# A change to a kernel

A Trainium2 kernel in Tile. Each change is traced through the code before it is run; then its result is given, and at the end why.

## The inputs

From the reference program:

~~~python
D_MODEL = 2048
BATCH = 1
SEQ = 256
DEPTH = 1
N_Q_HEADS = 16
N_KV_HEADS = 2
HEAD_DIM = 64
Q_PER_KV = N_Q_HEADS // N_KV_HEADS
WINDOW = 128
BLOCK = 128
ATTN_WIDTH = N_Q_HEADS * HEAD_DIM
KV_WIDTH = N_KV_HEADS * HEAD_DIM
SSM_GROUP = 16
SSM_GROUPS = 32
SSM_WIDTH = SSM_GROUP * SSM_GROUPS
SSM_STATE = 64
DT_MIN = 0.001
DT_MAX = 0.1
D_FF = 5632
CONV_WIDTH = 3
RMS_EPS = 1e-6
IN_COLS = ATTN_WIDTH + 2 * KV_WIDTH + SSM_WIDTH + 2 * D_MODEL
SPLIT_POINTS = (ATTN_WIDTH, ATTN_WIDTH + KV_WIDTH, ATTN_WIDTH + 2 * KV_WIDTH,
                ATTN_WIDTH + 2 * KV_WIDTH + SSM_WIDTH,
                ATTN_WIDTH + 2 * KV_WIDTH + SSM_WIDTH + D_MODEL)
NEG_BIG = -1e30
kernel_name = "hybrid_swa_s5_convffn_block"
~~~

The reference program's inputs, by name, type and shape:

~~~text
x: float32 [1, 256, 2048]
attn_norm_g: float32 [1, 2048]
w_in: float32 [1, 2048, 5888]
b_in: float32 [1, 5888]
attn_sinks: float32 [1, 16]
ssm_a_re: float32 [1, 32, 64]
ssm_a_im: float32 [1, 32, 64]
ssm_log_dt: float32 [1, 32]
ssm_b_re: float32 [1, 32, 64, 16]
ssm_b_im: float32 [1, 32, 64, 16]
ssm_c_re: float32 [1, 32, 16, 64]
ssm_c_im: float32 [1, 32, 16, 64]
ssm_d: float32 [1, 512]
w_glu: float32 [1, 512, 1024]
b_glu: float32 [1, 1024]
w_branch_attn: float32 [1, 1024, 2048]
w_branch_ssm: float32 [1, 512, 2048]
w_out: float32 [1, 2048, 2048]
ffn_norm_g: float32 [1, 2048]
w_up: float32 [1, 2048, 11264]
conv_w: float32 [1, 3, 5632]
conv_b: float32 [1, 5632]
w_down: float32 [1, 5632, 2048]
final_norm_g: float32 [2048]
~~~

## The kernel

This version passes the check below.

~~~python
import math
from contextlib import ExitStack
import concourse.bass as bass
import concourse.tile as tile
from concourse import mybir
from concourse._compat import with_exitstack
F32 = mybir.dt.float32
F32R = mybir.dt.float32r
I32 = mybir.dt.int32
AF = mybir.ActivationFunctionType
ALU = mybir.AluOpType
AX = mybir.AxisListType
P = 128
T = 256
NK = 16
D_MODEL = 2048
D_FF = 5632
NFF = D_FF // P
EPS = 1e-6
NJ = 16
LOOK = 5
TAIL = 3
WARM = 12
UNIT_NS = 2621.0
SLACK = 6300.0
G_COLS = {"ag": (0, 16), "fg": (16, 16), "fin": (32, 16)}
P_COLS = {}
_o = 0
for _n, _w in (("are", 16), ("aim", 16), ("ldt", 16), ("bin", 46), ("bglu", 8), ("d", 4), ("cb", 44), ("cw", 132),
               ("sink", 16)):
    P_COLS[_n] = (_o, _w)
    _o += _w
NPAR = _o
SLOPES = [2.0 ** (-8.0 * (h + 1) / 16.0) for h in range(16)]
LOG2E = 1.4426950408889634
MAGIC = 1.5 * 2.0 ** 23
def _pieces(v, n, bits):
    out = []
    for _ in range(n - 1):
        e = math.floor(math.log2(abs(v)))
        q = 2.0 ** (e - bits + 1)
        p = math.floor(v / q) * q
        out.append(p)
        v -= p
    out.append(v)
    return out
TWO_PI = _pieces(2.0 * math.pi, 5, 9)
LN2 = _pieces(math.log(2.0), 2, 14)
def _blocks():
    out = [("q0", NK, 4), ("kv", NK, 2), ("u", NK, 4), ("q1", NK, 4)]
    out += [(f"ga{c}", NK, 4) for c in range(4)]
    out += [(f"gs{c}", NK, 4) for c in range(4)]
    out += [(f"A{c}", 8, 4) for c in range(3)]
    out += [("glu0", 4, 4), ("glu1", 4, 4), ("A3", 8, 4)]
    out += [(f"S{c}", 4, 4) for c in range(4)]
    out += [(f"o{c}", NK, 4) for c in range(4)]
    out += [(f"up{c}", NK, 4) for c in range(22)]
    out += [(f"dn{c}", NFF, 4) for c in range(4)]
    return out
class Tally:
    ns = 0.0
def _free(ap):
    n = 1
    for d in ap.shape[1:]:
        n *= d
    return n
def dve_ns(name, a, k):
    o = k["out"] if "out" in k else a[0]
    n = _free(a[1]) if name == "tensor_reduce" else _free(o)
    rate = {"reciprocal": 6.3, "tensor_scalar": 0.53, "tensor_copy": 0.53, "memset": 0.3}.get(name, 1.042)
    return 70.0 + rate * n + (70.0 if n < 300 else 0.0)
def pe_ns(name, a, k):
    n = _free(a[0])
    return 2.5 + n * 0.4167 * (4 if name == "matmul" and a[1].dtype == F32 else 1)
class Counted:
    def __init__(self, engine, tally, cost):
        self._e, self._t, self._c = engine, tally, cost
    def __getattr__(self, name):
        fn = getattr(self._e, name)
        def call(*a, **k):
            self._t.ns += self._c(name, a, k)
            return fn(*a, **k)
        return call
@with_exitstack
def hybrid_block_kernel(
    ctx: ExitStack,
    tc: tile.TileContext,
    xT: bass.AP,
    xn: bass.AP,
    wst: bass.AP,
    gpar: bass.AP,
    par: bass.AP,
    cst: bass.AP,
    ssmb: bass.AP,
    ssmc: bass.AP,
    out: bass.AP,
):
    nc = tc.nc
    load_v, load_pe = Tally(), Tally()
    V, S, PE = Counted(nc.vector, load_v, dve_ns), nc.scalar, Counted(nc.tensor, load_pe, pe_ns)
    base = ctx.enter_context(tc.tile_pool(name="base", bufs=1))
    strm = ctx.enter_context(tc.tile_pool(name="strm", bufs=1))
    accp = ctx.enter_context(tc.tile_pool(name="accp", bufs=2, space=bass.MemoryType.PSUM))
    axp = ctx.enter_context(tc.tile_pool(name="axp", bufs=1, space=bass.MemoryType.PSUM))
    ctx.enter_context(tc.manual_schedule())
    def open_pool(name):
        cm = tc.tile_pool(name=name, bufs=1)
        return cm, cm.__enter__()
    def close_pool(cm):
        cm.__exit__(None, None, None)
    gp = base.tile([P, 48], F32, tag="gp", name="gp")
    pr = base.tile([P, NPAR], F32, tag="pr", name="pr")
    eps = base.tile([P, 1], F32, tag="eps", name="eps")
    ones = base.tile([P, P], F32, tag="ones", name="ones")
    ident = base.tile([P, P], F32, tag="ident", name="ident")
    rs = base.tile([P, T], F32, tag="rs", name="rs1")
    hb = base.tile([P, 40], F32, tag="hb", name="hb")
    Ah = base.tile([P, NK, T], F32R, tag="Ah", name="xgh")
    Al = base.tile([P, NK, T], F32R, tag="Al", name="xgl")
    mid_cm, mid = open_pool("mid")
    X = mid.tile([P, NK, T], F32, tag="tS", name="x_in")
    ath = mid.tile([P, 8, T], F32R, tag="ath", name="ath")
    atl = mid.tile([P, 8, T], F32R, tag="atl", name="atl")
    p1_cm, p1 = open_pool("p1")
    cs = p1.tile([P, 384], F32, tag="cs", name="cs")
    bT = p1.tile([P, 4, 2, P], F32, tag="bT", name="bT")
    cT = p1.tile([P, 2, NJ, 32], F32, tag="cT", name="cT")
    uY = p1.tile([P, 4, T], F32, tag="uY", name="uY")
    kvT = p1.tile([P, 2, T], F32, tag="kvT", name="kvT")
    vtok = p1.tile([P, 2, P], F32, tag="vtok", name="vtok")
    dist = cs
    def G(name, i):
        o = G_COLS[name][0]
        return gp[:, o + i : o + i + 1]
    def pcol(name, i=0, n=1):
        o = P_COLS[name][0]
        return pr[:, o + i : o + i + n]
    blocks = _blocks()
    units = []
    for name, K, m in blocks:
        kw = 1024 // (m * P)
        for k0 in range(0, K, kw):
            units.append((name, K, m, k0, kw))
    NU = len(units)
    raws = {}
    def load(u, parts=1):
        if u >= NU:
            return
        raws[u] = strm.tile([P, 1024], F32, tag="raw", name=f"raw{u}", bufs=4)
        n = 1024 // parts
        for i in range(parts):
            nc.sync.dma_start(raws[u][:, i * n : (i + 1) * n], wst[u, :, i * n : (i + 1) * n])
    prepped = {}
    def prep(i, parts=1):
        if i >= NU:
            return
        raw = raws.pop(i)
        hi = strm.tile([P, 1024], F32R, tag="whi", name=f"whi{i}", bufs=LOOK)
        lo = strm.tile([P, 1024], F32R, tag="wlo", name=f"wlo{i}", bufs=LOOK)
        n = 1024 // parts
        for j in range(parts):
            sl = slice(j * n, (j + 1) * n)
            S.copy(hi[:, sl], raw[:, sl])
            V.tensor_tensor(lo[:, sl], raw[:, sl], hi[:, sl].bitcast(F32), op=ALU.subtract)
        prepped[i] = (hi, lo)
        load(i + 4)
    def split(dh, dl, src):
        S.copy(dh, src)
        V.tensor_tensor(dl, src, dh.bitcast(F32), op=ALU.subtract)
    def bc(ap, n):
        return ap.unsqueeze(1).to_broadcast([P, n, ap.shape[-1]])
    def xg(k, gname):
        S.activation(Ah[:, k], X[:, k], AF.Identity, scale=G(gname, k))
        V.scalar_tensor_tensor(out=Al[:, k], in0=X[:, k], scalar=G(gname, k), in1=Ah[:, k].bitcast(F32),
                               op0=ALU.mult, op1=ALU.subtract)
    def rstd(ss, nm, v, y):
        S.activation(v, ss, AF.Identity, bias=eps, scale=1.0 / D_MODEL)
        S.activation(y, v, AF.Sqrt)
        V.reciprocal(y, y)
        V.tensor_tensor(nm, y, y, op=ALU.mult)
        V.scalar_tensor_tensor(out=nm, in0=nm, scalar=-0.5, in1=v, op0=ALU.mult, op1=ALU.mult)
        V.scalar_tensor_tensor(out=y, in0=nm, scalar=1.5, in1=y, op0=ALU.add, op1=ALU.mult)
    def fold(sq):
        V.tensor_tensor(sq[:, 0:2], sq[:, 0:2], sq[:, 2:4], op=ALU.add)
        V.tensor_tensor(sq[:, 0], sq[:, 0], sq[:, 1], op=ALU.add)
    V.memset(ones, 1.0)
    V.memset(eps, EPS)
    S.activation(hb[:, 0:1], eps, AF.Identity)
    nc.sync.dma_start(gp, gpar)
    nc.sync.dma_start(pr[:, 0:48], par[:, 0:48])
    nc.sync.dma_start(X[:, 0:1], xT[:, 0:1])
    load(0, 2)
    nc.sync.dma_start(X[:, 1:4], xT[:, 1:4])
    load(1)
    nc.sync.dma_start(X[:, 4:8], xT[:, 4:8])
    load(2)
    nc.sync.dma_start(X[:, 8:12], xT[:, 8:12])
    load(3)
    nc.sync.dma_start(X[:, 12:16], xT[:, 12:16])
    nc.sync.dma_start(pr[:, 48:], par[:, 48:])
    warm = axp.tile([P, P], F32, tag="at", name="warm", bufs=2)
    for i in range(WARM):
        PE.matmul(warm, ones, ones, start=True, stop=True)
    st = {}
    bq8 = base.tile([P, 8], F32, tag="bq8", name="bq8")
    def ev_u(acc):
        V.tensor_tensor(uY, acc, bc(rs, 4), op=ALU.mult)
        for i in range(4):
            S.activation(uY[:, i], uY[:, i], AF.Identity, bias=pcol("bin", i))
    def ev_kv(acc):
        V.tensor_tensor(kvT, acc, bc(rs, 2), op=ALU.mult)
        for i in range(2):
            S.activation(kvT[:, i], kvT[:, i], AF.Identity, bias=pcol("bin", 4 + i))
    def ev_q(b, acc):
        if b == 0:
            st["qT"] = p1.tile([P, 8, T], F32, tag="qT", name="qT")
        qT = st["qT"]
        d = qT[:, 4 * b : 4 * b + 4]
        V.scalar_tensor_tensor(out=d, in0=acc, scalar=0.125, in1=bc(rs, 4), op0=ALU.mult, op1=ALU.mult)
        for i in range(4 * b, 4 * b + 4):
            S.activation(qT[:, i], qT[:, i], AF.Identity, bias=bq8[:, i : i + 1])
    def ev_gate(dst, b, off, acc):
        d = dst[:, 4 * b : 4 * b + 4]
        V.tensor_tensor(d, acc, bc(rs, 4), op=ALU.mult)
        for i in range(4 * b, 4 * b + 4):
            S.activation(dst[:, i], dst[:, i], AF.Tanh, bias=hb[:, off + i : off + i + 1], scale=0.5)
    def g_norm1():
        s8 = p1.tile([P, 2, 4], F32, tag="s8", name="s8")
        ss = p1.tile([P, 2], F32, tag="ss1", name="ss1")
        v = p1.tile([P, 2], F32, tag="sv1", name="sv1")
        y = p1.tile([P, 2], F32, tag="sy1", name="sy1")
        t2 = p1.tile([P, 2], F32, tag="st1", name="st1")
        dg = p1.tile([P, 2, P], F32, tag="ot", name="dg")
        for h in range(2):
            for q in range(4):
                xq = st["xt"][:, h, 512 * q : 512 * q + 512]
                S.activation(xq, xq, AF.Square, accum_out=s8[:, h, q : q + 1])
            yield 1
        V.tensor_tensor(s8[:, :, 0:2], s8[:, :, 0:2], s8[:, :, 2:4], op=ALU.add)
        V.tensor_tensor(ss, s8[:, :, 0], s8[:, :, 1], op=ALU.add)
        yield 1
        rstd(ss, t2, v, y)
        V.tensor_scalar(hb[:, 0:32], pcol("bin", 14, 32), 0.5, None, op0=ALU.mult)
        V.tensor_scalar(hb[:, 32:40], pcol("bglu", 0, 8), 0.5, None, op0=ALU.mult)
        V.tensor_scalar(bq8, pcol("bin", 6, 8), 0.125, None, op0=ALU.mult)
        yield 1
        for h in range(2):
            S.activation(dg[:, h], ident, AF.Identity, scale=y[:, h : h + 1])
        yield 2
        ps = axp.tile([P, 2, P], F32, tag="at", name="rsb", bufs=2)
        for h in range(2):
            PE.matmul(ps[:, h], ones, dg[:, h], start=True, stop=True)
        yield 1
        S.copy(rs, ps.rearrange("p h t -> p (h t)"))
    def g_ssm():
        sp = p1.tile([P, 22, NJ], F32, tag="sp", name="sp")
        ki = p1.tile([P, NJ], I32, tag="ki", name="ki")
        E128 = p1.tile([P, 3, NJ], F32, tag="E128", name="E128")
        def t(i):
            return sp[:, i]
        def tt(o, a, b, op):
            V.tensor_tensor(o, a, b, op=op)
        def ts(o, a, s1, op0, s2=None, op1=None):
            if s2 is None:
                V.tensor_scalar(o, a, s1, None, op0=op0)
            else:
                V.tensor_scalar(o, a, s1, s2, op0=op0, op1=op1)
        def stt(o, a, s, b, op0, op1):
            V.scalar_tensor_tensor(out=o, in0=a, scalar=s, in1=b, op0=op0, op1=op1)
        def expo(dst, src, w0):
            xc, kf, r, q = t(w0), t(w0 + 1), t(w0 + 2), t(w0 + 3)
            yield ts(xc, src, -87.0, ALU.max, 88.0, ALU.min)
            yield ts(kf, xc, LOG2E, ALU.mult, MAGIC, ALU.add)
            yield ts(kf, kf, MAGIC, ALU.subtract)
            yield stt(r, kf, -LN2[0], xc, ALU.mult, ALU.add)
            yield stt(r, kf, -LN2[1], r, ALU.mult, ALU.add)
            yield ts(q, r, 1.0 / 5040.0, ALU.mult)
            for c in (1.0 / 720.0, 1.0 / 120.0, 1.0 / 24.0, 1.0 / 6.0, 0.5, 1.0):
                yield stt(q, q, c, r, ALU.add, ALU.mult)
            yield ts(ki, kf, 127.0, ALU.add, 2.0 ** 23, ALU.mult)
            yield stt(dst, q, 1.0, ki.bitcast(F32), ALU.add, ALU.mult)
        def angle():
            yield tt(th, aim, dt, ALU.mult)
            yield ts(n, th, 1.0 / (2.0 * math.pi), ALU.mult, MAGIC, ALU.add)
            yield ts(n, n, MAGIC, ALU.subtract)
            yield stt(r, n, -TWO_PI[0], th, ALU.mult, ALU.add)
            for pc in TWO_PI[1:]:
                yield stt(r, n, -pc, r, ALU.mult, ALU.add)
            yield ts(r, r, -3.1415925, ALU.max, 3.1415925, ALU.min)
        def recip_den():
            yield tt(t1, are, are, ALU.mult)
            yield tt(t2, aim, aim, ALU.mult)
            yield tt(t1, t1, t2, ALU.add)
            yield V.reciprocal(den, t1)
        def together(a, b, group):
            k = 0
            live = [a, b]
            while live:
                for c in list(live):
                    try:
                        next(c)
                    except StopIteration:
                        live.remove(c)
                k += 1
                if k % group == 0:
                    yield 1
        are, aim, ldt = pcol("are", 0, NJ), pcol("aim", 0, NJ), pcol("ldt", 0, NJ)
        dt, mag, th, n, r, sn, cn, sh, abr, abi, zr, zi, t1, t2, t3, t4, den, ar = [t(i) for i in range(18)]
        yield from together(expo(dt, ldt, 18), recip_den(), 5)
        tt(ar, are, dt, ALU.mult)
        yield from together(angle(), expo(mag, ar, 18), 5)
        S.activation(sn, r, AF.Sin)
        S.activation(sh, r, AF.Sin, scale=0.5)
        yield 1
        tt(abi, mag, sn, ALU.mult)
        tt(cn, sh, sh, ALU.mult)
        ts(cn, cn, -2.0, ALU.mult, 1.0, ALU.add)
        tt(t3, abi, are, ALU.mult)
        tt(abr, mag, cn, ALU.mult)
        tt(t2, abi, aim, ALU.mult)
        ts(abr, abr, 1.0, ALU.subtract)
        tt(t4, abr, aim, ALU.mult)
        tt(t1, abr, are, ALU.mult)
        tt(t3, t3, t4, ALU.subtract)
        tt(t1, t1, t2, ALU.add)
        tt(zi, t3, den, ALU.mult)
        tt(zr, t1, den, ALU.mult)
        yield 1
        E = base.tile([P, 2, NJ, P], F32, tag="X", name="E")
        V.memset(E[:, 0, :, 0:1], 1.0)
        V.memset(E[:, 1, :, 0:1], 0.0)
        V.tensor_copy(E[:, 0, :, 1:2], cn.unsqueeze(2))
        V.tensor_copy(E[:, 1, :, 1:2], sn.unsqueeze(2))
        L = 1
        while L < P:
            cnt = L if L < 64 else 63
            jn = min(NJ, 256 // L) if L < 64 else 2
            for j0 in range(0, NJ, jn):
                js = slice(j0, j0 + jn)
                a = p1.tile([P, 2, jn, cnt], F32, tag="T1", name=f"ea{L}_{j0}", bufs=2)
                b = p1.tile([P, 2, jn, cnt], F32, tag="T2", name=f"eb{L}_{j0}", bufs=2)
                lr = E[:, 0:1, js, L : L + 1].to_broadcast([P, 2, jn, cnt])
                li = E[:, 1:2, js, L : L + 1].to_broadcast([P, 2, jn, cnt])
                src = E[:, :, js, 1 : cnt + 1]
                if L == 64:
                    for j in range(jn):
                        S.activation(a[:, :, j], src[:, :, j], AF.Identity, scale=E[:, 0, j0 + j, L : L + 1])
                        S.activation(b[:, :, j], src[:, :, j], AF.Identity, scale=E[:, 1, j0 + j, L : L + 1])
                    yield 1
                else:
                    tt(a, src, lr, ALU.mult)
                    tt(b, src, li, ALU.mult)
                tt(E[:, 0, js, L + 1 : L + 1 + cnt], a[:, 0], b[:, 1], ALU.subtract)
                tt(E[:, 1, js, L + 1 : L + 1 + cnt], a[:, 1], b[:, 0], ALU.add)
                if L >= 8:
                    yield 1
            L *= 2
        er, ei = E[:, 0, :, 64], E[:, 1, :, 64]
        tt(t1, er, er, ALU.mult)
        tt(t2, ei, ei, ALU.mult)
        tt(E128[:, 0], t1, t2, ALU.subtract)
        tt(t1, er, ei, ALU.mult)
        ts(E128[:, 1], t1, 2.0, ALU.mult)
        ts(E128[:, 2], t1, -2.0, ALU.mult)
        yield 1
        while "consts" not in st:
            yield 1
        def z3(a):
            return a.unsqueeze(2).to_broadcast([P, NJ, 32])
        wa = p1.tile([P, NJ, 32], F32, tag="T1", name="cwa", bufs=2)
        wb = p1.tile([P, NJ, 32], F32, tag="T2", name="cwb", bufs=2)
        tt(wa, cT[:, 0], z3(zi), ALU.mult)
        tt(wb, cT[:, 1], z3(zi), ALU.mult)
        tt(cT[:, 0], cT[:, 0], z3(zr), ALU.mult)
        tt(cT[:, 1], cT[:, 1], z3(zr), ALU.mult)
        tt(cT[:, 0], cT[:, 0], wb, ALU.subtract)
        stt(cT[:, 1], cT[:, 1], -1.0, wa, ALU.mult, ALU.subtract)
        yield 1
        def bE(ri, j):
            return E[:, ri, j].unsqueeze(1).unsqueeze(1).to_broadcast([P, 2, 2, P])
        def pq_mm(j):
            c, i = j // 4, j % 4
            rows = slice(32 * i, 32 * i + 32)
            pq = axp.tile([P, 2, 2, P], F32, tag="pq", name=f"pq{j}")
            for ri in range(2):
                PE.matmul(pq[:, ri], bT[rows, c, ri], uY[rows, c], start=True, stop=True,
                          tile_position=(32 * i, 0))
            return pq
        while "u" not in st:
            yield 1
        pq = pq_mm(0)
        yield 1
        yps = {}
        def y_mm(j, x):
            c, i = j // 4, j % 4
            if i == 0:
                yps[c] = axp.tile([P, T], F32, tag="yp", name=f"yp{c}")
            o = yps[c][32 * i : 32 * i + 32]
            PE.matmul(o, cT[:, 0, j], x[:, 0], start=True, stop=False, tile_position=(0, 32 * i))
            PE.matmul(o, cT[:, 1, j], x[:, 1], start=False, stop=True, tile_position=(0, 32 * i))
        def y_ev(c):
            stt(uY[:, c], uY[:, c], pcol("d", c), yps[c], ALU.mult, ALU.add)
        x = None
        for j in range(NJ):
            a = p1.tile([P, 2, 2, P], F32, tag="T1", name=f"va{j}", bufs=2)
            b = p1.tile([P, 2, 2, P], F32, tag="T2", name=f"vb{j}", bufs=2)
            tt(a, pq, bE(0, j), ALU.mult)
            tt(b, pq, bE(1, j), ALU.mult)
            tt(a[:, 0], a[:, 0], b[:, 1], ALU.add)
            tt(a[:, 1], a[:, 1], b[:, 0], ALU.subtract)
            yield 1
            if j:
                y_mm(j - 1, x)
            Z = p1.tile([P, 2, 2, P], F32, tag="Z", name=f"z{j}", bufs=2)
            ini = p1.tile([P, 4], F32, tag="ini", name=f"ini{j}", bufs=2)
            mb = mag[:, j : j + 1].to_broadcast([P, P])
            for ri in range(2):
                V.tensor_tensor_scan(Z[:, ri, 0], mb, a[:, ri, 0], 0.0, op0=ALU.mult, op1=ALU.add)
            ts(ini[:, 2:4], Z[:, :, 0, 127], E128[:, 0, j : j + 1], ALU.mult)
            stt(ini[:, 0:1], Z[:, 1, 0, 127:128], E128[:, 2, j : j + 1], ini[:, 2:3], ALU.mult, ALU.add)
            stt(ini[:, 1:2], Z[:, 0, 0, 127:128], E128[:, 1, j : j + 1], ini[:, 3:4], ALU.mult, ALU.add)
            for ri in range(2):
                V.tensor_tensor_scan(Z[:, ri, 1], mb, a[:, ri, 1], ini[:, ri : ri + 1], op0=ALU.mult, op1=ALU.add)
            yield 1
            if j + 1 < NJ:
                pq = pq_mm(j + 1)
            x = p1.tile([P, 2, 2, P], F32, tag="T1", name=f"xa{j}", bufs=2)
            b = p1.tile([P, 2, 2, P], F32, tag="T2", name=f"xb{j}", bufs=2)
            tt(x, Z, bE(0, j), ALU.mult)
            tt(b, Z, bE(1, j), ALU.mult)
            tt(x[:, 0], x[:, 0], b[:, 1], ALU.subtract)
            tt(x[:, 1], x[:, 1], b[:, 0], ALU.add)
            if j % 4 == 0 and j:
                y_ev(j // 4 - 1)
            yield 2
        yield 1
        y_mm(NJ - 1, x)
        yield 1
        y_ev(3)
        st["ssm_done"] = True
    def g_attn():
        qT = st["qT"]
        nsink = p1.tile([P, 16], F32, tag="nsink", name="nsink")
        V.tensor_scalar(nsink, pcol("sink", 0, 16), -1.0, None, op0=ALU.mult)
        vp = axp.tile([P, 2, P], F32, tag="at", name="vp", bufs=2)
        for n in range(2):
            PE.transpose(vp[:, n], kvT[:, 1, n * P : (n + 1) * P], ident)
        yield 1
        S.copy(vtok, vp)
        for i in range(8):
            Sc = p1.tile([P, 2, 3, P], F32, tag="Sc", name=f"sc{i}")
            sps = []
            for h in range(2):
                rows = slice(64 * h, 64 * h + 64)
                ps = axp.tile([P, 3, P], F32, tag="at", name=f"sp{i}_{h}", bufs=2)
                PE.matmul(ps[:, 0], qT[rows, i, 0:P], kvT[rows, 0, 0:P], start=True, stop=True,
                          tile_position=(64 * h, 0))
                PE.matmul(ps[:, 1:3], qT[rows, i, P:T], kvT[rows, 0, 0:T], start=True, stop=True,
                          tile_position=(64 * h, 0))
                sps.append(ps)
            yield 1
            n6 = p1.tile([P, 2, 3], F32, tag="n6", name=f"n6_{i}", bufs=2)
            nm = p1.tile([P, 2, 2], F32, tag="nm", name=f"nm{i}", bufs=2)
            sm = p1.tile([P, 2, 2], F32, tag="sm", name=f"sm{i}", bufs=2)
            es = p1.tile([P, 2, 2], F32, tag="es", name=f"es{i}", bufs=2)
            nsb = nsink[:, 2 * i : 2 * i + 2].unsqueeze(2).to_broadcast([P, 2, 2])
            for h in range(2):
                V.scalar_tensor_tensor(out=Sc[:, h], in0=dist.rearrange("p (s k) -> p s k", s=3),
                                       scalar=-SLOPES[i + 8 * h], in1=sps[h], op0=ALU.mult, op1=ALU.add)
            V.tensor_reduce(n6, Sc, AX.X, ALU.max, negate=True)
            V.tensor_tensor(n6[:, :, 1:2], n6[:, :, 1:2], n6[:, :, 2:3], op=ALU.min)
            V.tensor_tensor(nm, n6[:, :, 0:2], nsb, op=ALU.min)
            V.tensor_tensor(es, nm, nsb, op=ALU.subtract)
            yield 1
            for h in range(2):
                S.activation(Sc[:, h, 0], Sc[:, h, 0], AF.Exp, bias=nm[:, h, 0:1], accum_out=sm[:, h, 0:1])
                S.activation(Sc[:, h, 1:3], Sc[:, h, 1:3], AF.Exp, bias=nm[:, h, 1:2], accum_out=sm[:, h, 1:2])
            S.activation(es, es, AF.Exp)
            yield 2
            V.tensor_tensor(sm, sm, es, op=ALU.add)
            V.reciprocal(sm, sm)
            PT = p1.tile([P, 2, 3, P], F32, tag="PT", name=f"pt{i}")
            for h in range(2):
                pp = axp.tile([P, 3, P], F32, tag="at", name=f"pp{i}_{h}", bufs=2)
                for s in range(3):
                    PE.transpose(pp[:, s], Sc[:, h, s], ident)
                S.copy(PT[:, h], pp)
            yield 1
            ov = axp.tile([P, 2, 2, 64], F32, tag="at", name=f"ov{i}", bufs=2)
            for h in range(2):
                cols = slice(64 * h, 64 * h + 64)
                PE.matmul(ov[:, 0, h], PT[:, h, 0], vtok[:, 0, cols], start=(h == 0), stop=True,
                          skip_group_check=True)
                PE.matmul(ov[:, 1, h], PT[:, h, 1], vtok[:, 0, cols], start=False, stop=False,
                          skip_group_check=True)
                PE.matmul(ov[:, 1, h], PT[:, h, 2], vtok[:, 1, cols], start=False, stop=True,
                          skip_group_check=True)
            ot = p1.tile([P, 2, 2, 64], F32, tag="ot", name=f"ot{i}")
            for n in range(2):
                for h in range(2):
                    S.activation(ot[:, n, h], ov[:, n, h], AF.Identity, scale=sm[:, h, n : n + 1])
            yield 1
            op = axp.tile([P, T], F32, tag="at", name=f"op{i}", bufs=2)
            for n in range(2):
                PE.transpose(op[:, n * P : (n + 1) * P], ot[:, n].rearrange("p h d -> p (h d)"), ident)
            yield 1
            at = p1.tile([P, T], F32, tag="at", name=f"at{i}")
            S.copy(at, op)
            split(ath[:, i], atl[:, i], at)
            yield 1
        st["attn_done"] = True
    def g_act():
        while not ("ssm_done" in st and "attn_done" in st):
            yield 1
        st["sy"] = base.tile([P, 4, 4, T], F32R, tag="X", name="sy")
        S.activation(uY, uY, AF.Gelu)
        split(st["sy"][:, 0], st["sy"][:, 1], uY)
    def g_norm2():
        sq = st["sq"]
        fold(sq)
        yield 3
        pn = axp.tile([P, 2], F32, tag="at", name="ssn2", bufs=2)
        for h in range(2):
            PE.matmul(pn[:, h : h + 1], sq[:, 0, h * P : (h + 1) * P], ones[:, 0:1], start=True, stop=True)
        yield 1
        n2 = mid.tile([P, 3, 2], F32, tag="ath", name="n2")
        dg = mid.tile([P, 2, P], F32, tag="atl", name="dg2")
        rstd(pn, n2[:, 0], n2[:, 1], n2[:, 2])
        for h in range(2):
            V.tensor_scalar(dg[:, h], ident, n2[:, 2, h : h + 1], None, op0=ALU.mult)
        yield 2
        ps = axp.tile([P, 2, P], F32, tag="at", name="rsb2", bufs=2)
        for h in range(2):
            PE.matmul(ps[:, h], ones, dg[:, h], start=True, stop=True)
        st["rs2"] = base.tile([P, T], F32, tag="rs", name="rs2")
        yield 1
        S.copy(st["rs2"], ps.rearrange("p h t -> p (h t)"))
        close_pool(st["p2cm"])
        close_pool(mid_cm)
        st["ffncm"], fp = open_pool("ffn")
        st["ffn"] = fp
        st["Hh"] = fp.tile([P, NFF, T], F32R, tag="Hh", name="Hh")
        st["Hl"] = fp.tile([P, NFF, T], F32R, tag="Hl", name="Hl")
        st["gb"] = []
        for i in range(2):
            g = fp.tile([P, 2, T + 2], F32, tag=f"gb{i}", name=f"gb{i}")
            V.memset(g[:, :, 0:2], 0.0)
            st["gb"].append(g)
    gens = []
    clock = {"dve": 0.0}
    def spawn(g, wait=0, filler=False):
        gens.append([wait, g, filler])
    def step_gens():
        for e in list(gens):
            if e[0] > 1:
                e[0] -= 1
                continue
            if e[2] and clock["dve"] + load_v.ns > load_pe.ns + SLACK:
                continue
            try:
                e[0] = next(e[1])
                while e[0] == 0:
                    e[0] = next(e[1])
            except StopIteration:
                gens.remove(e)
    def ev_A(b, acc):
        d = st["tA"][:, 4 * b : 4 * b + 4]
        V.scalar_tensor_tensor(out=d, in0=d, scalar=1.0, in1=acc, op0=ALU.add, op1=ALU.mult)
    def ev_S(b, acc):
        d, e = st["tS"][:, 4 * b : 4 * b + 4], st["tA"][:, 4 * b : 4 * b + 4]
        V.scalar_tensor_tensor(out=d, in0=d, scalar=1.0, in1=acc, op0=ALU.add, op1=ALU.mult)
        V.tensor_tensor(e, e, d, op=ALU.add)
        split(st["mh"][:, 4 * b : 4 * b + 4], st["ml"][:, 4 * b : 4 * b + 4], e)
    def ev_glu(b, acc):
        y = st["p2"].tile([P, 2, T], F32, tag="gy", name=f"gy{b}")
        g = st["p2"].tile([P, 2, T], F32, tag="gg", name=f"gg{b}")
        for i in range(2):
            S.activation(g[:, i], acc[:, 2 + i], AF.Tanh, bias=hb[:, 32 + 4 * b + 2 + i : 32 + 4 * b + 3 + i], scale=0.5)
        for i in range(2):
            S.activation(y[:, i], acc[:, i], AF.Identity, bias=hb[:, 32 + 4 * b + i : 32 + 4 * b + 1 + i], scale=0.5)
        V.scalar_tensor_tensor(out=y, in0=g, scalar=1.0, in1=y, op0=ALU.add, op1=ALU.mult)
        split(st["sy"][:, 2, 2 * b : 2 * b + 2], st["sy"][:, 3, 2 * b : 2 * b + 2], y)
    def squares(src, b):
        if b == 0:
            S.activation(st["sq"], src, AF.Square)
        else:
            s2 = st["sq2"]
            S.activation(s2, src, AF.Square)
            V.tensor_tensor(st["sq"], st["sq"], s2, op=ALU.add)
    def ev_o(b, acc):
        Xr = st["X"]
        d = Xr[:, 4 * b : 4 * b + 4]
        V.scalar_tensor_tensor(out=d, in0=acc, scalar=0.5, in1=d, op0=ALU.mult, op1=ALU.add)
        for k in range(4 * b, 4 * b + 4):
            S.activation(st["Ah"][:, k], Xr[:, k], AF.Identity, scale=G("fg", k))
            V.scalar_tensor_tensor(out=st["Al"][:, k], in0=Xr[:, k], scalar=G("fg", k),
                                   in1=st["Ah"][:, k].bitcast(F32), op0=ALU.mult, op1=ALU.subtract)
        squares(d, b)
    def ev_up(j, acc):
        rs2, fp = st["rs2"], st["ffn"]
        g = st["gb"][j % 2]
        y = fp.tile([P, 2, T], F32, tag="cy", name=f"cy{j}", bufs=2)
        v = fp.tile([P, 2, T], F32, tag="cv", name=f"cv{j}", bufs=1)
        V.tensor_tensor(g[:, :, 2 : T + 2], acc[:, 2:4], bc(rs2, 2), op=ALU.mult)
        V.tensor_tensor(v, acc[:, 0:2], bc(rs2, 2), op=ALU.mult)
        for i in range(2):
            c = 2 * j + i
            S.activation(y[:, i], g[:, i, 2 : T + 2], AF.Identity, bias=pcol("cb", c), scale=pcol("cw", 3 * c + 2))
            for tap in (1, 0):
                V.scalar_tensor_tensor(out=y[:, i], in0=g[:, i, tap : T + tap], scalar=pcol("cw", 3 * c + tap),
                                       in1=y[:, i], op0=ALU.mult, op1=ALU.add)
        S.activation(y, y, AF.Gelu)
        V.tensor_tensor(v, v, y, op=ALU.mult)
        split(st["Hh"][:, 2 * j : 2 * j + 2], st["Hl"][:, 2 * j : 2 * j + 2], v)
    def ev_dn(b, acc):
        d = st["X"][:, 4 * b : 4 * b + 4]
        V.tensor_tensor(d, d, acc, op=ALU.add)
        squares(d, b)
        for k in range(4 * b, 4 * b + 4):
            S.activation(st["xo"][:, k], st["X"][:, k], AF.Identity, scale=G("fin", k))
    ssm = g_ssm()
    st["tS"] = st["tA"] = None
    st["xt"] = mid.tile([P, 2, D_MODEL], F32, tag="tA", name="xt")
    for i in range(LOOK):
        xg(2 * i, "ag")
        if i:
            xg(2 * i + 1, "ag")
        prep(i, 4 if i == 0 else 1)
        if i == 0:
            xg(1, "ag")
        next(ssm)
        if i == 1:
            nc.sync.dma_start(ident, cst[:, 0:P])
            nc.sync.dma_start(cs, cst[:, P:512])
        if i in (2, 3):
            nc.sync.dma_start(st["xt"][:, i - 2], xn[i - 2])
    spawn(g_norm1(), 3)
    spawn(ssm, 1, True)
    spawn(g_act(), 60)
    def evac(name, acc):
        if name == "u":
            ev_u(acc)
            st["u"] = True
        elif name == "kv":
            ev_kv(acc)
            spawn(g_attn(), 2)
        elif name[0] == "q":
            ev_q(int(name[1]), acc)
        elif name[:2] == "ga":
            if st["tA"] is None:
                st["tA"] = mid.tile([P, NK, T], F32, tag="tA", name="tA")
            ev_gate(st["tA"], int(name[2]), 0, acc)
        elif name[:2] == "gs":
            if st["tS"] is None:
                st["tS"] = mid.tile([P, NK, T], F32, tag="tS", name="tS")
            ev_gate(st["tS"], int(name[2]), 16, acc)
        elif name[0] == "A":
            ev_A(int(name[1]), acc)
        elif name[0] == "S":
            ev_S(int(name[1]), acc)
        elif name[:3] == "glu":
            ev_glu(int(name[3]), acc)
        elif name[0] == "o":
            ev_o(int(name[1]), acc)
        elif name[:2] == "up":
            ev_up(int(name[2:]), acc)
        elif name[:2] == "dn":
            ev_dn(int(name[2]), acc)
    def begin(name):
        if name == "glu0":
            assert not gens
            close_pool(p1_cm)
            st["p2cm"], st["p2"] = open_pool("p2")
            p2 = st["p2"]
            st["mh"] = p2.tile([P, NK, T], F32R, tag="mh", name="mh")
            st["ml"] = p2.tile([P, NK, T], F32R, tag="ml", name="ml")
        elif name == "o0":
            st["X"] = base.tile([P, NK, T], F32, tag="X", name="xres")
            nc.gpsimd.dma_start(st["X"], xT)
            st["Ah"] = base.tile([P, NK, T], F32R, tag="Ah", name="x2h")
            st["Al"] = base.tile([P, NK, T], F32R, tag="Al", name="x2l")
            A2 = mid.tile([P, 2, 4, T], F32, tag="tA", name="sqA")
            st["sq"], st["sq2"] = A2[:, 0], A2[:, 1]
        elif name == "dn0":
            st["xo"] = base.tile([P, NK, T], F32, tag="Ah", name="xo")
            A2 = base.tile([P, 2, 4, T], F32, tag="Al", name="sqB")
            st["sq"], st["sq2"] = A2[:, 0], A2[:, 1]
    def mover(name):
        if name[0] == "A":
            return ath, atl
        if name[:3] == "glu":
            return st["sy"][:, 0], st["sy"][:, 1]
        if name[0] == "S":
            return st["sy"][:, 2], st["sy"][:, 3]
        if name[0] == "o":
            return st["mh"], st["ml"]
        if name[:2] == "up":
            return st["Ah"], st["Al"]
        if name[:2] == "dn":
            return st["Hh"], st["Hl"]
        return Ah, Al
    def g_pre():
        fold(st["sq"])
        d = base.tile([P, 1], F32, tag="dmy", name="dmy")
        S.activation(d, eps, AF.Sqrt)
        yield 1
    acc = None
    tail, deferred = [], []
    for i, (name, K, m, k0, kw) in enumerate(units):
        if k0 == 0:
            begin(name)
            assert name != "A0" or "attn_done" in st
            acc = accp.tile([P, m, T], F32, tag="acc", name=f"acc_{name}")
        mh, ml = mover(name)
        hi, lo = prepped.pop(i)
        hi = hi.rearrange("p (k m c) -> p k m c", k=kw, m=m)
        lo = lo.rearrange("p (k m c) -> p k m c", k=kw, m=m)
        if name == "dn3" and i >= NU - TAIL:
            tail.append((k0, hi, lo))
            prep(i + LOOK)
            continue
        for kk in range(kw):
            k = k0 + kk
            for c in range(m):
                o = acc[:, c]
                first = k == 0 and c % 2 == 0
                last = k == K - 1
                PE.matmul(o, hi[:, kk, c], mh[:, k], start=first, stop=False, skip_group_check=True)
                PE.matmul(o, hi[:, kk, c], ml[:, k], start=False, stop=False, skip_group_check=True)
                PE.matmul(o, lo[:, kk, c], mh[:, k], start=False, stop=last, skip_group_check=True)
        if i + LOOK < 8:
            xg(2 * (i + LOOK), "ag")
            xg(2 * (i + LOOK) + 1, "ag")
        if i == 4:
            nc.sync.dma_start(bT, ssmb)
            nc.sync.dma_start(cT, ssmc)
            st["consts"] = True
        clock["dve"] = max(clock["dve"], load_pe.ns - 2 * UNIT_NS - load_v.ns)
        step_gens()
        prep(i + LOOK)
        for d in list(deferred):
            if i >= d[0]:
                deferred.remove(d)
                evac(*d[1:])
        if k0 + kw == K:
            if name == "q0":
                deferred.append((i + 2, name, acc))
            else:
                evac(name, acc)
            if name == "o3":
                spawn(g_norm2(), 1)
            if name == "dn2":
                spawn(g_pre(), 2)
    Hh, Hl, Xr, xo, sq = st["Hh"], st["Hl"], st["X"], st["xo"], st["sq"]
    n3 = st["ffn"].tile([P, 3, 2], F32, tag="cy", name="n3", bufs=2)
    dg = st["ffn"].tile([P, 2, P], F32, tag="cv", name="dg3")
    s3 = st["sq2"]
    def half(h):
        return slice(h * P, (h + 1) * P)
    def products(h, c):
        for k0, hi, lo in tail:
            for kk in range(2):
                k = k0 + kk
                o = acc[:, c, half(h)]
                PE.matmul(o, hi[:, kk, c], Hh[:, k, half(h)], start=False, stop=False, skip_group_check=True)
                PE.matmul(o, hi[:, kk, c], Hl[:, k, half(h)], start=False, stop=False, skip_group_check=True)
                PE.matmul(o, lo[:, kk, c], Hh[:, k, half(h)], start=False, stop=k == NFF - 1, skip_group_check=True)
        d = Xr[:, 12 + c, half(h)]
        V.tensor_tensor(d, d, acc[:, c, half(h)], op=ALU.add)
        S.activation(s3[:, c, half(h)], d, AF.Square)
    def sums(h):
        ps = axp.tile([P, 1], F32, tag="at", name=f"ss3_{h}", bufs=2)
        PE.matmul(ps, sq[:, 0, half(h)], ones[:, 0:1], start=True, stop=False)
        for c in range(4):
            PE.matmul(ps, s3[:, c, half(h)], ones[:, 0:1], start=False, stop=c == 3)
        rstd(ps, n3[:, 0, h : h + 1], n3[:, 1, h : h + 1], n3[:, 2, h : h + 1])
        V.tensor_scalar(dg[:, h], ident, n3[:, 2, h : h + 1], None, op0=ALU.mult)
        for c in range(4):
            S.activation(xo[:, 12 + c, half(h)], Xr[:, 12 + c, half(h)], AF.Identity, scale=G("fin", 12 + c))
    def finish(h):
        ps = axp.tile([P, P], F32, tag="at", name=f"rsb3_{h}", bufs=2)
        PE.matmul(ps, ones, dg[:, h], start=True, stop=True)
        for c in range(0, NK, 4):
            o = xo[:, c : c + 4, half(h)]
            V.tensor_tensor(o, o, bc(ps, 4), op=ALU.mult)
            nc.sync.dma_start(out[:, c : c + 4, half(h)], o)
    order = (0, 2, 1, 3)
    for c in order:
        products(0, c)
    for n, c in enumerate(order):
        products(1, c)
        if n == 0:
            sums(0)
        if n == 2:
            finish(0)
    sums(1)
    finish(1)
    close_pool(st["ffncm"])
def _layout(inp):
    import numpy as np
    f = {k: np.asarray(v) for k, v in inp.items()}
    f = {k: (v[0] if k not in ("x", "final_norm_g") else v) for k, v in f.items()}
    w_in = f["w_in"]
    heads = np.concatenate([np.r_[i * 64 : i * 64 + 64, (i + 8) * 64 : (i + 8) * 64 + 64] for i in range(8)])
    q, kv, u = w_in[:, :1024], w_in[:, 1024:1280], w_in[:, 1280:1792]
    ga, gs = w_in[:, 1792:3840], w_in[:, 3840:5888]
    q = q[:, heads]
    glu, wa, wsm, wo = f["w_glu"], f["w_branch_attn"][heads], f["w_branch_ssm"], f["w_out"]
    up, dn = f["w_up"], f["w_down"]
    def chunks(w):
        K, n = w.shape
        kc = 1024 // n
        w = w.reshape(K // P // kc, kc, P, n)
        return w.transpose(0, 2, 1, 3).reshape(K // P // kc, P, 1024)
    def col(w, b):
        return chunks(w[:, 512 * b : 512 * b + 512])
    parts = [col(q, 0), chunks(kv), chunks(u), col(q, 1)]
    parts += [col(ga, b) for b in range(4)] + [col(gs, b) for b in range(4)]
    parts += [col(wa, b) for b in range(3)]
    for b in range(2):
        parts.append(chunks(np.concatenate([glu[:, 256 * b : 256 * b + 256], glu[:, 512 + 256 * b : 768 + 256 * b]], 1)))
    parts += [col(wa, 3)] + [col(wsm, b) for b in range(4)] + [col(wo, b) for b in range(4)]
    for j in range(22):
        parts.append(chunks(np.concatenate([up[:, 256 * j : 256 * j + 256],
                                            up[:, D_FF + 256 * j : D_FF + 256 * j + 256]], 1)))
    parts += [col(dn, b) for b in range(4)]
    wst = np.concatenate(parts, 0)
    def cols(v):
        return v.reshape(-1, P).T
    gpar = np.concatenate([cols(f["attn_norm_g"]), cols(f["ffn_norm_g"]), cols(f["final_norm_g"])], 1)
    b = f["b_in"]
    bi = np.concatenate([b[1280:1792], b[1024:1280], b[:1024][heads], b[1792:]])
    bg = cols(f["b_glu"])[:, [0, 1, 4, 5, 2, 3, 6, 7]]
    def gp(a):
        return a.reshape(NJ, 2, 64).transpose(1, 2, 0).reshape(P, NJ)
    ldt = np.repeat(f["ssm_log_dt"][:, None], 64, 1)
    order = np.array([[i, i + 8] for i in range(8)]).reshape(-1)
    par = np.concatenate([
        gp(f["ssm_a_re"]), gp(f["ssm_a_im"]), gp(ldt), cols(bi), bg, cols(f["ssm_d"]), cols(f["conv_b"]),
        f["conv_w"].reshape(3, NFF, P).transpose(2, 1, 0).reshape(P, 3 * NFF),
        np.broadcast_to(f["attn_sinks"][order], (P, 16)),
    ], 1)
    qi = np.arange(P)[:, None]
    ki = np.arange(P)[None, :]
    cur = np.where(ki <= qi, qi - ki, 1e32)
    prev = np.where(ki > qi, qi + P - ki, 1e32)
    cst = np.concatenate([np.eye(P), cur, prev, cur], 1).astype(np.float32)
    ssmb = np.zeros((4, 2, 16, 4, 2, 2, 64), np.float32)
    for ri, n in enumerate(("ssm_b_re", "ssm_b_im")):
        bb = f[n].reshape(4, 4, 2, 64, 16)
        for g2 in range(2):
            ssmb[:, g2, :, :, ri, g2, :] = bb[:, :, g2].transpose(1, 3, 0, 2)
    ssmb = ssmb.reshape(P, 4, 2, P)
    ssmc = np.zeros((2, 64, 2, NJ, 2, 16), np.float32)
    for ri, n in enumerate(("ssm_c_re", "ssm_c_im")):
        cc = f[n].reshape(NJ, 2, 16, 64)
        for g2 in range(2):
            ssmc[g2, :, ri, :, g2, :] = cc[:, g2].transpose(2, 0, 1)
    ssmc = ssmc.reshape(P, 2, NJ, 32)
    xT = f["x"][0].T.reshape(NK, P, T).transpose(1, 0, 2)
    return {"xT": xT, "xn": f["x"][0].reshape(2, P, D_MODEL), "wst": wst, "gpar": gpar, "par": par, "cst": cst, "ssmb": ssmb, "ssmc": ssmc}
def kernel(**inputs):
    import numpy as _np
    import concourse.bacc as _bacc
    import concourse.tile as _tile
    from concourse import mybir as _mybir
    from concourse.bass_utils import run_bass_kernel_spmd as _run
    nc = _bacc.Bacc("TRN2", target_bir_lowering=False, num_devices=1)
    arrays, args = {}, []
    for name, a in _layout(inputs).items():
        a = _np.ascontiguousarray(a)
        arrays[f"in_{name}_dram"] = a
        args.append(nc.dram_tensor(f"in_{name}_dram", a.shape, _mybir.dt.from_np(a.dtype), kind="ExternalInput").ap())
    args.append(nc.dram_tensor("out_0_dram", (P, NK, T), _mybir.dt.float32, kind="ExternalOutput").ap())
    with _tile.TileContext(nc) as tc:
        hybrid_block_kernel(tc, *args)
    r = _run(nc, [arrays], core_ids=[0])
    got = r.results[0]["out_0_dram"]
    return _np.ascontiguousarray(got.transpose(1, 0, 2).reshape(D_MODEL, T).T).reshape(1, T, D_MODEL)
~~~

## The check

Each version is built for the chip and then run in the instruction-level simulator with its race detector on. The run must end, and the outputs must be finite and agree with the reference within bounds. A version can fail by a data race, a semaphore race, a deadlock, NaN or inf, wrong values, a read of memory that it has not written, or a refusal by the build. The simulator fills memory that was never written with NaN and refuses most reads of bytes that still belong to an earlier tile. Tile gives a tile its slot at its first write; tiles of one tag take their slots in the order in which the code first writes them, while other ready work may be reordered; a deadlock over slots is found when the kernel is built.

## Change 1, to the kernel above

~~~diff
--- before.py
+++ after.py
@@ -22,7 +22,7 @@
 TAIL = 3
 WARM = 12
 UNIT_NS = 2621.0
-SLACK = 6300.0
+SLACK = 9000.0
 G_COLS = {"ag": (0, 16), "fg": (16, 16), "fin": (32, 16)}
 P_COLS = {}
 _o = 0
@@ -86,7 +86,6 @@
     ctx: ExitStack,
     tc: tile.TileContext,
     xT: bass.AP,
-    xn: bass.AP,
     wst: bass.AP,
     gpar: bass.AP,
     par: bass.AP,
@@ -163,7 +162,8 @@
             S.copy(hi[:, sl], raw[:, sl])
             V.tensor_tensor(lo[:, sl], raw[:, sl], hi[:, sl].bitcast(F32), op=ALU.subtract)
         prepped[i] = (hi, lo)
-        load(i + 4)
+        if i >= 4:
+            load(i + 4)
     def split(dh, dl, src):
         S.copy(dh, src)
         V.tensor_tensor(dl, src, dh.bitcast(F32), op=ALU.subtract)
@@ -187,17 +187,13 @@
     V.memset(eps, EPS)
     S.activation(hb[:, 0:1], eps, AF.Identity)
     nc.sync.dma_start(gp, gpar)
-    nc.sync.dma_start(pr[:, 0:48], par[:, 0:48])
     nc.sync.dma_start(X[:, 0:1], xT[:, 0:1])
     load(0, 2)
-    nc.sync.dma_start(X[:, 1:4], xT[:, 1:4])
-    load(1)
-    nc.sync.dma_start(X[:, 4:8], xT[:, 4:8])
-    load(2)
-    nc.sync.dma_start(X[:, 8:12], xT[:, 8:12])
-    load(3)
-    nc.sync.dma_start(X[:, 12:16], xT[:, 12:16])
-    nc.sync.dma_start(pr[:, 48:], par[:, 48:])
+    nc.sync.dma_start(X[:, 1:2], xT[:, 1:2])
+    nc.sync.dma_start(pr[:, 0:48], par[:, 0:48])
+    for i in range(1, 4):
+        nc.sync.dma_start(X[:, 2 * i : 2 * i + 2], xT[:, 2 * i : 2 * i + 2])
+        load(i)
     warm = axp.tile([P, P], F32, tag="at", name="warm", bufs=2)
     for i in range(WARM):
         PE.matmul(warm, ones, ones, start=True, stop=True)
@@ -225,27 +221,29 @@
         for i in range(4 * b, 4 * b + 4):
             S.activation(dst[:, i], dst[:, i], AF.Tanh, bias=hb[:, off + i : off + i + 1], scale=0.5)
     def g_norm1():
-        s8 = p1.tile([P, 2, 4], F32, tag="s8", name="s8")
-        ss = p1.tile([P, 2], F32, tag="ss1", name="ss1")
+        sq = mid.tile([P, 2, 4, T], F32, tag="tA", name="sq1")
         v = p1.tile([P, 2], F32, tag="sv1", name="sv1")
         y = p1.tile([P, 2], F32, tag="sy1", name="sy1")
         t2 = p1.tile([P, 2], F32, tag="st1", name="st1")
         dg = p1.tile([P, 2, P], F32, tag="ot", name="dg")
+        S.activation(sq[:, 0], X[:, 0:4], AF.Square)
+        for b in range(1, 4):
+            S.activation(sq[:, 1], X[:, 4 * b : 4 * b + 4], AF.Square)
+            V.tensor_tensor(sq[:, 0], sq[:, 0], sq[:, 1], op=ALU.add)
+            if b < 3:
+                yield 1
+        fold(sq[:, 0])
+        yield 2
+        ss = axp.tile([P, 2], F32, tag="at", name="ssn1", bufs=2)
         for h in range(2):
-            for q in range(4):
-                xq = st["xt"][:, h, 512 * q : 512 * q + 512]
-                S.activation(xq, xq, AF.Square, accum_out=s8[:, h, q : q + 1])
-            yield 1
-        V.tensor_tensor(s8[:, :, 0:2], s8[:, :, 0:2], s8[:, :, 2:4], op=ALU.add)
-        V.tensor_tensor(ss, s8[:, :, 0], s8[:, :, 1], op=ALU.add)
+            PE.matmul(ss[:, h : h + 1], sq[:, 0, 0, h * P : (h + 1) * P], ones[:, 0:1], start=True, stop=True)
         yield 1
         rstd(ss, t2, v, y)
+        for h in range(2):
+            V.tensor_scalar(dg[:, h], ident, y[:, h : h + 1], None, op0=ALU.mult)
         V.tensor_scalar(hb[:, 0:32], pcol("bin", 14, 32), 0.5, None, op0=ALU.mult)
         V.tensor_scalar(hb[:, 32:40], pcol("bglu", 0, 8), 0.5, None, op0=ALU.mult)
         V.tensor_scalar(bq8, pcol("bin", 6, 8), 0.125, None, op0=ALU.mult)
-        yield 1
-        for h in range(2):
-            S.activation(dg[:, h], ident, AF.Identity, scale=y[:, h : h + 1])
         yield 2
         ps = axp.tile([P, 2, P], F32, tag="at", name="rsb", bufs=2)
         for h in range(2):
@@ -620,21 +618,21 @@
             S.activation(st["xo"][:, k], st["X"][:, k], AF.Identity, scale=G("fin", k))
     ssm = g_ssm()
     st["tS"] = st["tA"] = None
-    st["xt"] = mid.tile([P, 2, D_MODEL], F32, tag="tA", name="xt")
     for i in range(LOOK):
         xg(2 * i, "ag")
         if i:
             xg(2 * i + 1, "ag")
         prep(i, 4 if i == 0 else 1)
+        if i < 4:
+            load(i + 4)
         if i == 0:
             xg(1, "ag")
         next(ssm)
-        if i == 1:
-            nc.sync.dma_start(ident, cst[:, 0:P])
-            nc.sync.dma_start(cs, cst[:, P:512])
-        if i in (2, 3):
-            nc.sync.dma_start(st["xt"][:, i - 2], xn[i - 2])
-    spawn(g_norm1(), 3)
+        if i < 4:
+            nc.sync.dma_start(X[:, 2 * i + 8 : 2 * i + 10], xT[:, 2 * i + 8 : 2 * i + 10])
+    nc.sync.dma_start(pr[:, 48:], par[:, 48:])
+    nc.sync.dma_start(ident, cst[:, 0:P])
+    spawn(g_norm1(), 2)
     spawn(ssm, 1, True)
     spawn(g_act(), 60)
     def evac(name, acc):
@@ -732,6 +730,7 @@
             xg(2 * (i + LOOK), "ag")
             xg(2 * (i + LOOK) + 1, "ag")
         if i == 4:
+            nc.sync.dma_start(cs, cst[:, P:512])
             nc.sync.dma_start(bT, ssmb)
             nc.sync.dma_start(cT, ssmc)
             st["consts"] = True
@@ -744,7 +743,7 @@
                 evac(*d[1:])
         if k0 + kw == K:
             if name == "q0":
-                deferred.append((i + 2, name, acc))
+                deferred.append((i + 3, name, acc))
             else:
                 evac(name, acc)
             if name == "o3":
@@ -858,7 +857,7 @@
             ssmc[g2, :, ri, :, g2, :] = cc[:, g2].transpose(2, 0, 1)
     ssmc = ssmc.reshape(P, 2, NJ, 32)
     xT = f["x"][0].T.reshape(NK, P, T).transpose(1, 0, 2)
-    return {"xT": xT, "xn": f["x"][0].reshape(2, P, D_MODEL), "wst": wst, "gpar": gpar, "par": par, "cst": cst, "ssmb": ssmb, "ssmc": ssmc}
+    return {"xT": xT, "wst": wst, "gpar": gpar, "par": par, "cst": cst, "ssmb": ssmb, "ssmc": ssmc}
 def kernel(**inputs):
     import numpy as _np
     import concourse.bacc as _bacc
~~~

### Trace

1. Hunks in order.
 - `SLACK` 6300 → 9000: gates the filler `ssm` in `step_gens`.
 - Argument `xn` leaves the signature.
 - `prep` calls `load(i + 4)` only for i >= 4 (tag `raw`, 4 slots).
 - Start DMAs: X in pieces 0:1, 1:2, 2:4, 4:6, 6:8; `pr[:, 0:48]` moves; X 8:16, `pr[:, 48:]` leave this place.
 - `g_norm1`: squares of X in `sq1` (tag `tA`), PSUM `ssn1` (tag `at`), `dg` from VectorE; tags `s8`, `ss1` go.
 - LOOK loop: `load(i + 4)` and X pieces inside; `pr[:, 48:]` and `ident` after; `spawn(g_norm1(), 2)`; `xt` goes.
 - `cs` DMA moves to unit 4.
 - q0 evacuation deferred to i + 3.
 - `_layout` drops `xn`.

2. Arguments. The dict gives xT, wst, gpar, par, cst, ssmb, ssmc, then out; the signature has the same eight in that order. The only readers of `xn` and `st["xt"]` were the removed lines. Names match.

3. Raw stream. Loads 0..3 come first. Trip 0: `prep(0)` pops raw0, then `load(4)` takes its slot. Trips 1, 2, 3 give loads 5, 6, 7. Trip 4: `prep(4)` pops raws[4], which exists, and issues `load(8)` itself. Unit 0 calls `prep(5)`, popping raws[5], then `load(9)`. No index is skipped or loaded twice; with four slots, each load waits only on a prep earlier in the code.

4. X pieces against readers. `xg(0)`, `xg(1)` read pieces issued before the loop. Trips 1 to 3 read X[2..7], issued in `for i in range(1, 4)` as 2:4, 4:6, 6:8. Trip 4 reads X[8], X[9], issued in trip 0 as 8:10. Units 0, 1, 2 read 10..15, issued in trips 1 to 3 as 10:12, 12:14, 14:16. Every column is written before its read in code order, and Tile makes the read wait on the DMA's completion.

5. Can the sync queue stall in a ring? X[8:10] stands behind `load(4)`, which needs raw0's two readers: the ACT copies and VectorE subtractions of `prep(0)`. Those sit behind only `xg(0)`, startup work and raw0's DMA, all earlier. `pr[:, 48:]` and `ident` stand behind `load(8)`, needing `prep(4)`, which follows `xg(8)`, `xg(9)`, needing X[8:10], already ahead in the queue. `cs` at unit 4 stands behind `load(12)`, issued by `prep(8)` at unit 3; that needs whi's slot from unit 3's matmuls, again earlier. All arrows point backward.

6. `g_norm1` by trips. wait 2: unit 0 decrements. Unit 1 squares X[0:4] and X[4:8] and adds. Unit 2 handles X[8:12]; unit 3 X[12:16] and `fold`, `yield 2`. Unit 4 decrements. Unit 5 issues the `ss` matmuls. Unit 6 does `rstd`, `dg`, hb, bq8, then `yield 2`. Unit 7 decrements. Unit 8 issues `rsb`; unit 9 copies `rs`.
 Is `rs` there for q0? q0 has 8 units, its last is 7, so the evacuation comes at unit 10, after that. kv (units 8 to 11) evacuates at 11.

7. Does the later q0 evacuation collide on `acc`? accp has two slots: q0 and kv. The third, for u, is first written at unit 12; q0 is read at 10. `g_attn` is spawned at 11 with wait 2, starts at 13, and `st["qT"]` was set at 10. The `dist` read is at unit 15, `cs` is issued at 4. Ordered.

8. Shapes in the new norm. `fold(sq[:, 0])` receives [128, 4, 256] and leaves the total in index 0. lhsT = `sq[:, 0, 0, h * P : (h + 1) * P]` is 128x128 fp32, rhs `ones[:, 0:1]`, out [128, 1]: the per-token sum. Does the second `start=True` harm column 0 in the same bank? The Trainium skill's PSUM page says `first_mm` clears the bits, not the data, and nothing accumulates later, so column 0 keeps its value.
 `rstd` reads `ss` from PSUM by ACT only, into SBUF `v`; legal. It writes `t2`, `y`, both allocated. `dg` uses `ident` with a [P,1] scalar; `ident` was DMAed before the units. hb and bq8 read pr columns 48 and up, also issued before the units.

9. Tags. `sq1` takes 2*4*256*4 = 8192 bytes in `tA`, whose largest tile is 16384, so the slot does not grow. Its last read is unit 5; `tA` for gates is first written at ga0's end, unit 35. `at` goes warm, ss, rsb, vp: two slots, each predecessor read out first (warm has only matmul writers). PSUM banks stay 4 + 2 + 1 + 1 = 8. X (tag `tS`) is last read at unit 3; `tS` gates come after unit 60.

10. Early readers of `pr`: the first ssm steps read columns 0..47, DMAed before the loop. The later `pr[:, 48:]` DMA is disjoint. 

11. Filler pacing: can ssm miss `assert not gens` at glu0, unit 104 (28 + 64 + 12)? The new norm adds about 3*1137 + 1010 + 416 ns of VectorE load, less a few hundred removed, roughly 4.5 us; SLACK gives back 2.7 us. The u wait ends at unit 19. By unit 19: load_pe 2.6 + 52.4, plus 9.0 = 64 us; other VectorE work about 44 us, so ssm may have used 20 us of about 26 before its j loop. It thus enters that loop late, about 37, and the loop takes 4 units per j, 64 in all: ssm ends near 103.
 At unit 100, load_pe is about 2.6 + 265 + 46 (the fp32 attention and SSM matmuls counted at 4x) + 9 = 322 us against total load_v near 294 us. The filler is not gated there, so it ends just before 104. The attention ends near unit 78, before A0 at 92; `g_act` stands after ssm in `gens` and runs in the same step. The assertion holds by estimate.

12. Does an earlier or later ssm change any slot order? T1, T2, Z, ini, pq and yp are used in ssm alone; E (tag `X`) precedes `sy`, which waits on `ssm_done`. cT is guarded by `consts` at unit 4. Pacing moves only the interleaving.

13. Weighing. No step leaves a fault. The riskiest new access is `rs` feeding q0, closed by `deferred.append((i + 3, name, acc))` against the copy at unit 9; next comes the ssm deadline, an estimate with almost no units to spare. A pass is forecast.

Verdict before the run: it passes the check (chance of passing: 91 in 100).

### Result

The version passed the check.

## Why change 1 passed

A near version read memory that it had not written, or went out of bounds:

~~~text
RuntimeError: Attempt to read data for sbuf tensor rs1_74 (id: 11) accessed memory that's uninitialized
~~~

From that version to this one:

~~~diff
--- before.py
+++ after.py
@@ -228,9 +228,9 @@
         dg = p1.tile([P, 2, P], F32, tag="ot", name="dg")
         S.activation(sq[:, 0], X[:, 0:4], AF.Square)
-        yield 1
         for b in range(1, 4):
             S.activation(sq[:, 1], X[:, 4 * b : 4 * b + 4], AF.Square)
             V.tensor_tensor(sq[:, 0], sq[:, 0], sq[:, 1], op=ALU.add)
-            yield 1
+            if b < 3:
+                yield 1
         fold(sq[:, 0])
         yield 2
@@ -240,10 +240,9 @@
         yield 1
         rstd(ss, t2, v, y)
+        for h in range(2):
+            V.tensor_scalar(dg[:, h], ident, y[:, h : h + 1], None, op0=ALU.mult)
         V.tensor_scalar(hb[:, 0:32], pcol("bin", 14, 32), 0.5, None, op0=ALU.mult)
         V.tensor_scalar(hb[:, 32:40], pcol("bglu", 0, 8), 0.5, None, op0=ALU.mult)
         V.tensor_scalar(bq8, pcol("bin", 6, 8), 0.125, None, op0=ALU.mult)
-        yield 1
-        for h in range(2):
-            S.activation(dg[:, h], ident, AF.Identity, scale=y[:, h : h + 1])
         yield 2
         ps = axp.tile([P, 2, P], F32, tag="at", name="rsb", bufs=2)
@@ -634,5 +633,5 @@
     nc.sync.dma_start(pr[:, 48:], par[:, 48:])
     nc.sync.dma_start(ident, cst[:, 0:P])
-    spawn(g_norm1(), 3)
+    spawn(g_norm1(), 2)
     spawn(ssm, 1, True)
     spawn(g_act(), 60)
@@ -745,5 +744,5 @@
         if k0 + kw == K:
             if name == "q0":
-                deferred.append((i + 2, name, acc))
+                deferred.append((i + 3, name, acc))
             else:
                 evac(name, acc)
~~~

The place most likely to break is the first read of `rs` by the q0 evacuation, because the new norm goes through squares, a fold and an extra matmul.

In this version `spawn(g_norm1(), 2)` starts the generator at unit 1. `fold` comes at unit 3, the `ss` matmuls at 5, `rstd` and `dg` at 6, `rsb` at 8 and `S.copy(rs, ...)` at 9. q0 ends at unit 7 and is evacuated at 10; kv is evacuated at 11. Both follow the write in code order, so Tile makes each read wait.

The near version had wait 3 and three more yields: squares at units 2 to 5, fold at 6, `ss` at 8, `rstd` at 9, `dg` at 10, `rsb` at 12, copy at 13. Its `i + 2` put the q0 evacuation at 9, four units before the write. Hence the message about `rs1_74`, likely from `bc(rs, 4)` in `ev_q`.

Deferral by `i + 3` alone would still read at 10, and kv at 11. The shortened generator is what cures it. With the copy at 9, even `i + 2` would follow it, since `step_gens()` precedes the deferred loop (not run). The old kernel passed on exactly that order. The rule comes from the code and the message.

On a chip. No chip run of this version is shown, and a pass in the simulator leaves that open.

The trace in hindsight. The forecast was right. Step 6 decided it: recounting gives copy at unit 9, q0 at 10 and kv at 11, as it says.



Recounts that hold: the `acc` order in step 7 (u at 12, `dist` read at 15), glu0 at unit 104, 2.6 us for the warm matmuls, 52.4 us for 20 units, and roughly 4.5 us of added VectorE load.

Step 11 rested on estimates: ssm's 26 us before its loop, and the 322 and 294 us totals at unit 100. The pass settles that `assert not gens` held at glu0 and that the DMA order of step 5 has no ring. It does not confirm those totals.

To carry over. When a hand-stepped generator is lengthened, count its initial wait and every yield up to the unit that writes its result. Compare that unit with each consumer's evacuation unit, including the order of the two within one unit.
